# A change to a kernel

A Trainium2 kernel in raw Bass. Each change is traced through the code before it is run; then its result is given, and at the end why.

## The inputs

From the reference program:

~~~python
D_MODEL = 1024
BATCH = 1
SEQ = 512
DEPTH = 2
GRID_W = 64
NA_HEADS = 8
NA_HEAD_DIM = 64
NA_WIN_ROWS = 8
NA_WIN_COLS = 16
NA_W = NA_HEADS * NA_HEAD_DIM
RET_HEADS = 4
RET_QK_DIM = 128
RET_V_DIM = 256
RET_CHUNK = 128
RET_QK_W = RET_HEADS * RET_QK_DIM
RET_V_W = RET_HEADS * RET_V_DIM
ROPE_BASE = 10000.0
IN_SIZES = (NA_W, NA_W, NA_W, RET_QK_W, RET_QK_W, RET_V_W, RET_V_W, D_MODEL, D_MODEL)
IN_SPLITS = tuple(int(s) for s in np.cumsum(IN_SIZES)[:-1])
D_IN = int(sum(IN_SIZES))
D_FF = 2816
CONV_W = 3
PLE_DIM = 256
LN_EPS = 1e-5
GN_EPS = 1e-6
DEEPNORM_ALPHA = (2.0 * DEPTH) ** 0.25
DEEPNORM_BETA = (8.0 * DEPTH) ** -0.25
DEPTH_2 = 1
D_MIX = D_MODEL
D_POOL = D_MIX // 2
D_SSM = D_MIX - D_POOL
POOL_WINDOWS = (2, 4, 8, 16)
N_POOL_GROUPS = len(POOL_WINDOWS)
POOL_GROUP = D_POOL // N_POOL_GROUPS
SSM_GROUP = 16
N_SSM_GROUPS = D_SSM // SSM_GROUP
SSM_STATE = 64
D_FF_2 = -(-8 * D_MODEL // (3 * 256)) * 256
RMS_EPS = 1e-6
DT_MIN = 1e-3
DT_MAX = 1e-1
def setup_inputs(seed=0):
    out = dict(first_inputs(seed))
    for name, value in second_inputs(seed + 1).items():
        if name != "x":
            out[name + "_2"] = value
    return out
def setup_inputs(seed=0):
    import zlib
    import numpy as np
    out = dict(_drawn_inputs(seed))
    spreads = {}
    factors = {'na_rpb': 48.0,
     'ret_decay_b': 21.408,
     'w_branch_a': 5.518,
     'conv_b': 8.0,
     'norm_mix_2': 6.115,
     'pool_scale_2': 6.814,
     'lam_re_2': 64.0,
     'lam_im_2': 42.6,
     'log_dt_2': 43.52,
     'b_re_2': 60.344,
     'b_im_2': 60.392,
     'c_re_2': 59.288,
     'c_im_2': 59.08,
     'b_glu_2': 200.0,
     'norm_ffn_2': 16.581,
     'norm_final_2': 22.443,
     'ret_decay_f': 23.848,
     'ln1_b': 8.0,
     'ln2_b': 8.0}
    for name, (base, spread) in spreads.items():
        noise = np.random.default_rng([zlib.crc32(name.encode()), seed]).standard_normal(out[name].shape)
        drawn = base * np.exp(spread * noise) if base else spread * noise
        out[name] = __import__('jax').numpy.asarray(drawn.astype(out[name].dtype))
    for name, factor in factors.items():
        out[name] = (out[name] * factor).astype(out[name].dtype)
    return out
~~~

## The kernel

This version passes the check below. Parts that the changes do not touch are left out, as marked.

~~~python
import concourse.bass as bass
from concourse import mybir
from contextlib import ExitStack
F32 = mybir.dt.float32
F32R = mybir.dt.float32r
ALU = mybir.AluOpType
ACT = mybir.ActivationFunctionType
P = 128
T = 512
D = 1024
KT = D // P
DEPTH = 2
GRID_W, ROWS, WIN_ROWS, WIN_COLS = 64, 8, 8, 16
NA_HEADS, NA_DH = 8, 64
CB = GRID_W // 16
HB, HC = GRID_W // 8, 8
KEYS = 4 * HC * ROWS
RET_H, RET_DK, RET_DV = 4, 128, 256
# ... lines 19 to 55 left out
SG, SCH, SN = 32, 16, 64
# ... lines 57 to 80 left out
def build(nc, a, out):
    ctx = ExitStack()
    with ctx:
        at = [nc.sbuf_base]
        def place(name, shape, dt=F32, offset=None):
            size = 4
            for s in shape[1:]:
                size *= s
            if offset is None:
                offset, at[0] = at[0], at[0] + (size + 31) // 32 * 32
            return nc.alloc_sbuf_tensor_at(name, shape, dt, offset=offset)
# ... lines 92 to 101 left out
        ident = place("ident", [P, P])
# ... lines 103 to 116 left out
        masks = place("masks", [P, 3, KEYS])
        at[0] += 3 * (3 * P - KEYS) * 4
# ... lines 119 to 127 left out
        tmp_at = at[0]
# ... lines 129 to 134 left out
        s_t = place("s_t", [P, 8, KEYS], offset=z_at)
        pr_hi = place("pr_hi", [P, 4, T], F32R, offset=z_at)
        pr_lo = place("pr_lo", [P, 4, T], F32R, offset=z_at + 8192)
        bias = place("bias", [P, 2, KEYS], offset=z_at + 8192)
        bias_raw = place("bias_raw", [P, 2, 3 * P], offset=z_at + 12288)
        masks_raw = [place(f"masks_raw{i}", [P, 3, 3 * P], offset=o) for i, o in enumerate((a_at + 24576, z_at - KT * T * 4))]
        na_q, na_k = (place(f"na_{n}", [P, T], F32R, offset=tmp_at + 2048 * i) for i, n in enumerate("qk"))
        r_v_lo = place("r_v_lo", [P, 4, RET_DV], F32R, offset=tmp_at)
        na_v = place("na_v", [P, CB, P], offset=tmp_at + 4096)
        r_q, r_k = (place(f"r_{n}", [P, T], offset=tmp_at + 6144 + 2048 * i) for i, n in enumerate("qk"))
        r_lo = [place(f"r_{n}_lo", [P, T], F32R, offset=tmp_at + 6144 + 2048 * i) for i, n in enumerate("qk")]
        r_tmp = place("r_tmp", [P, T], offset=tmp_at + 10240)
        na_lo = [place(f"na_{n}_lo", [P, T], F32R, offset=tmp_at + 12288 + 2048 * i) for i, n in enumerate("qk")]
# ... lines 148 to 154 stand in the diff
        d_tab = place("d_tab", [P, 7 * P])
        d_next = place("d_next", [P, 7 * P], offset=z_at - 4096)
        d_next_tmp = place("d_next_tmp", [P, 7 * P], offset=z_at - 8192)
        m_tmp = [place(f"m_tmp{i}", [P, T], offset=z_at + 2048 * i) for i in range(2)]
        sq = [place(f"sq{i}", [P, T], offset=a_at + 8192 + 2048 * i) for i in range(4)]
        sq_out = [place(f"sq_out{i}", [P, T], offset=tmp_at + 2048 * i) for i in range(KT)]
# ... lines 161 to 214 left out
        states = [place(f"states{q}", [P, 2, 4, NB], offset=o)
                  for q, o in enumerate((a_at, a_at + 4096, a_at + 28672, xh_at + 28672))]
# ... lines 217 to 226 left out
        gn_st = place("gn_st", [P, 4, 6])
        gn_mv = place("gn_mv", [P, 4, 2])
        assert at[0] <= nc.sbuf_usable_end, (at[0], nc.sbuf_usable_end)
        psum = ctx.enter_context(nc.psum_tensor("psum", [P, 8, T], F32))
        bank = [psum[:, i, :] for i in range(8)]
# ... lines 232 to 237 stand in the diff
        landed = [sem(f"unit_landed{i}") for i in range(RING)]
        hi_done = sem("unit_hi_done")
        lo_done = sem("unit_lo_done")
        unit_used = sem("unit_used")
        mid_done = sem("mid_unit_result_done")
# ... lines 243 to 253 left out
        vt_done, v_ready = sem("v_turned"), sem("v_ready")
        dterm_copy, dtab_moved = sem("decay_rates_copied"), sem("decay_table_moved")
        dterm, dtab_ready = sem("decay_terms"), sem("decay_table_ready")
        score_done = sem("score_done")
        s_free = [sem(f"score_bank_free{i}") for i in range(2)]
        masked, nmax_ready = sem("scores_masked"), sem("neg_max_ready")
        exp_done, inv_ready, p_ready = sem("exp_done"), sem("row_inverse"), sem("probs_ready")
        pt_done, pt_ready, pv_done = sem("probs_turned"), sem("probs_t_ready"), sem("pv_done")
        ya_ready = sem("ya_ready")
        rope_in, rope_sin, rope_cos, rope_ready = (sem(f"rope_{n}") for n in ("in", "sin", "cos", "ready"))
        o_done, gn_stat, gn_aggr = sem("ret_out_done"), sem("gn_stats"), sem("gn_aggr")
        std_ready, ginv_ready, o_norm = sem("gn_std"), sem("gn_inv"), sem("ret_out_normed")
        ot_done, ot_read = sem("ret_out_turned"), sem("yb_ready")
# ... lines 267 to 308 left out
        def block_view(ap):
            return ap.rearrange("p (r b c) -> p b r c", r=ROWS, b=CB)
        def key_view(ap):
            return ap.rearrange("p (r b c) -> p b r c", r=ROWS, b=HB)
        def in_key_order(copy, dst, src, done):
            for n, (block, half) in enumerate(((0, 1), (1, 0), (1, 1), (2, 0))):
                part = src[:, :, block * P:(block + 1) * P].rearrange("p m (r h c) -> p m r h c", r=ROWS, h=2)[:, :, :, half, :]
                copy(dst[:, :, 64 * n:64 * n + 64].rearrange("p m (r c) -> p m r c", r=ROWS), part).then_inc(done, 1)
        def key_cols(j):
            return slice(64 if j == 0 else 0, 192 if j == CB - 1 else KEYS)
        def first_key(j):
            return min(max(128 * j - 64, 0), T - KEYS)
# ... lines 321 to 326 stand in the diff
            return 0 if j == 0 else 2 if j == CB - 1 else 1
        def free_before(L, r, i=0):
            return L * (LAYER_R // 2) + i + r // 2 + 1
        def after_result(L, r, i=0):
            return bank_free[r % 2], free_before(L, r, i) + 1
        @block.sync
        def _(sp):
# ... lines 334 to 346 left out
            for dst, src in ((ident, "ident"), (pick, "pick")):
# ... lines 348 to 382 left out
        def _(pool):
# ... lines 384 to 426 left out
            chans, by_state = slice(0, SP_T * SN), slice(SP_T * SN, LAM)
# ... lines 428 to 627 left out
            def b_powers():
# ... lines 629 to 631 left out
                for n, j in enumerate(range(BT - 2, -1, -1)):
# ... lines 633 to 698 left out
        def _(pe):
            def passes(dst, lhs, rhs, start, stop, swapped=False):
                for n, (i, j) in enumerate(((0, 0), (0, 1), (1, 0))):
                    mm = pe.matmul(dst, lhs[i], rhs[j], start=start and n == 0, stop=stop and n == 2)
                return mm
            def take_unit(L, u, i=0):
                pe.wait_ge(lo_done, L * LAYER_U + i + u + 1)
            def take_bank(L, r, i=0):
                pe.wait_ge(bank_free[r % 2], free_before(L, r, i))
                return U_BANK[r % 2]
            def wt(u, k):
                s = u % RING
                return w_hi[s][:, k, :], w_lo[s][:, k, :]
            def feature_unit(L, u, r, rhs, ui=0, ri=0, inside=lambda k: None):
                take_unit(L, u, ui)
                dst = take_bank(L, r, ri)
                for k in range(KT):
                    inside(k)
                    mm = passes(dst[:, :], wt(u, k), rhs(k), k == 0, k == KT - 1)
                mm.then_inc(unit_used, 1)
            def x_parts(k):
                return xh[:, k, :], xl[:, k, :]
# ... lines 721 to 725 left out
            def first_units(L, u, r, x_done, ui=0, ri=0, parts=x_parts, inside=lambda k: None, steps=range(2, KT + 2)):
                dst = [U_BANK[(r + i) % 2][:, :] for i in range(2)]
                for k in range(KT + 4):
                    inside(k)
                    second = [c for c in range(KT) if steps[c] == k]
                    for i, low, c in ((0, False, k), (0, True, k - 1), (1, False, second[0] if second else -1), (1, True, k - 4)):
                        if not 0 <= c < KT:
                            continue
                        if low:
                            if i == 0:
                                pe.wait_ge(x_lo, x_done + (c + 1))
                            mm = low_pass(dst[i], wt(u + i, c), parts(c), c == KT - 1)
                            if c == KT - 1:
                                mm.then_inc(unit_used, 1)
                        else:
                            if c == 0:
                                take_unit(L, u + i, ui)
                                take_bank(L, r + i, ri)
                            if i == 0:
                                pe.wait_ge(x_hi, x_done + (c + 1))
                            high_passes(dst[i], wt(u + i, c), parts(c), c == 0)
            def token_units(L, u, r, half, ui=0, ri=0):
                take_unit(L, u + half, ui)
                for b in range(4):
                    if half == 0 and b % 2 == 0:
                        take_bank(L, r + b // 2, ri)
                    dst = U_BANK[(r + b // 2) % 2][:, b % 2 * RET_DV:(b % 2 + 1) * RET_DV]
                    for k in range(4):
                        s = (u + half) % RING
                        w_pair = [x[s][:, 2 * k:2 * k + 2, :].rearrange("p f n -> p (f n)") for x in (w_hi, w_lo)]
                        c = 4 * half + k
                        mm = passes(dst, (xh[:, c, b * P:(b + 1) * P], xl[:, c, b * P:(b + 1) * P]), w_pair,
                                    c == 0 and b % 2 == 0, c == KT - 1 and b % 2 == 1)
                mm.then_inc(unit_used, 1)
# ... lines 760 to 785 stand in the diff
                    pe.wait_ge(pe_params_in, 32)
# ... lines 787 to 847 stand in the diff
                    pe.wait_ge(*after_result(L, r, ri))
                for n in range(4):
                    dst = (O_BANK if n < 2 else Y_BANK)[:, (n % 2) * RET_DV:(n % 2 + 1) * RET_DV]
                    if n == 2:
                        pe.wait_ge(ya_ready, it + 1)
                    for m in range(4):
                        mm = passes(dst, [v[:, m, n * P:(n + 1) * P] for v in (pr_hi, pr_lo)], [v[:, m, :] for v in (r_v, r_v_lo)],
                                    m == 0, m == 3)
                    mm.then_inc(o_done, 1)
# ... lines 857 to 863 stand in the diff
                    mm.then_inc(ot_done, 1)
                feature_unit(L, 11, 11, x_parts, ui, ri)
            def branches(L, i):
                ui, ri = i * 8, i * 5
                it = L * 2 + i
                for g in range(2):
                    feature_unit(L, BR0 + g, BR_R0 + g, x_parts, ui, ri)
                pe.wait_ge(br_lo, L * 3 + 1)
                for m in range(4):
                    u = BR0 + 2 + m // 2
                    if m % 2 == 0:
                        take_unit(L, u, ui)
                    dst = take_bank(L, BR_R0 + 2 + m, ri)
                    for k in range(4):
                        mm = passes(dst[:, :], wt(u, 4 * (m % 2) + k), (ya_hi[:, k, :], ya_lo[:, k, :]), k == 0, k == 3)
                    mm.then_inc(unit_used if m % 2 else mid_done, 1)
                pe.wait_ge(br_lo, L * 3 + 3)
                for m in range(4):
                    feature_unit(L, BR0 + 4 + m, BR_R0 + 6 + m, lambda k: (yb_hi[:, k, :], yb_lo[:, k, :]), ui, ri)
# ... lines 883 to 898 left out
            def square_sum(tile, first, last):
                for i in range(4):
                    mm = pe.matmul(S_BANK[1][32 * i:32 * i + 32, 0:P], mean_w[:, 0:32], tile[:, i * P:(i + 1) * P], start=first, stop=last)
# ... lines 902 to 908 left out
            def spread(n, rs):
                pe.wait_ge(lrstd, n + 1)
                for i in range(4):
                    mm = pe.matmul(S_BANK[0][:, i * P:(i + 1) * P], pick[:, i, :], rs[:, 0:P], start=True, stop=True)
# ... lines 913 to 921 left out
            def out_proj(L):
# ... lines 923 to 936 left out
                for m in range(KT):
                    feature_unit(L, OUT0 + m, OUT_R0 + m, merged_parts,
                                 inside=mean_inside if m == KT - 2 else squares_inside if m == KT - 1 else lambda k: None)
                def product(m):
                    for k in range(PLE_T):
                        mm = passes(PLE_BANK[m][:, :], wt(PLE0, PLE_T * m + k), (p_hi[:, k, :], p_lo[:, k, :]), k == 0, k == PLE_T - 1)
                    mm.then_inc(unit_used if m == 3 else mid_done, 1)
# ... lines 944 to 953 left out
                take_unit(L, PLE0)
# ... lines 955 to 959 left out
            def ple(L):
                first_units(L, PLE0 + 1, PLE_R0, (L * 2 + 1) * KT)
                for m in range(2, KT):
                    feature_unit(L, PLE0 + 1 + m, PLE_R0 + m, x_parts)
                take_unit(L, PLE0 + 9)
                for m in range(4):
                    pe.wait_ge(ple_term, L * KT + (m + 1))
                    for k in range(PLE_T):
                        mm = passes(PLE_BANK[m][:, :], wt(PLE0 + 9, PLE_T * m + k), (p_hi[:, k, :], p_lo[:, k, :]), k == 0, k == PLE_T - 1)
                    mm.then_inc(unit_used if m == 3 else mid_done, 1)
            def down(L, u0, r0, split, inside=lambda i: None):
                for m in range(KT):
                    dst = take_bank(L, r0 + m)
                    for k in range(FT):
                        i = m * FT + k
                        inside(i)
                        if i % UT == 0:
                            take_unit(L, u0 + i // UT)
                        if m == 0:
                            pe.wait_ge(*split(k))
                        mm = passes(dst[:, :], wt(u0 + i // UT, i % UT), (g_hi[:, k, :], g_lo[:, k, :]), k == 0, k == FT - 1)
                        if i % UT == UT - 1:
                            mm.then_inc(unit_used, 1)
                        elif k == FT - 1:
                            mm.then_inc(mid_done, 1)
            def conv_kernel(q):
                for c in range(2):
                    for m in range(4):
                        r0 = m * 2 * SCH
                        mm = pe.matmul(T_BANK[0][r0:r0 + 2 * SCH, q * 2 * SCH * BT:(q + 1) * 2 * SCH * BT], b_st[:, c, 4 * q + m, :],
# ... lines 990 to 1016 left out
            def mixer():
# ... lines 1018 to 1021 left out
                def in_unit(m, dst):
                    take_unit(MIX, MIN_U0 + m)
                    for k in range(KT):
                        mm = passes(dst[:, :], wt(MIN_U0 + m, k), xm_parts(k), k == 0, k == KT - 1)
                    mm.then_inc(unit_used, 1)
                def block_inputs(q):
# ... lines 1028 to 1030 left out
                    for j in range(BT):
                        for c in range(2):
                            for k in range(4):
                                r0 = k * 2 * SCH
                                mm = pe.matmul(V_BANKS[:, k, c * NB:(c + 1) * NB],
                                               w_b2[r0:r0 + 2 * SCH, j, c, q, :, :].rearrange("p h n -> p (h n)"),
                                               by_place(u_all[r0:r0 + 2 * SCH, 4 + q, :])[:, :, j],
                                               start=j == 0 and c == 0, stop=j == BT - 1 and c == 1)
                    mm.then_inc(v_done, 1)
                Y = (Y_BANK, O_BANK, V_BANKS[:, 0, :], V_BANKS[:, 1, :])
# ... lines 1041 to 1048 left out
                def from_state(q):
                    pe.wait_ge(state_re, q + 1)
                    pe.wait_ge(state_im, q + 1)
                    for j in range(BT):
                        for c in range(2):
                            for m in range(4):
                                r0 = m * 2 * SCH
                                mm = pe.matmul(by_place(Y[q][r0:r0 + 2 * SCH, :])[:, 1:NB, j], c_pow[:, 4 * q + m, c, j + 1, :],
# ... lines 1057 to 1064 left out
                def half_units(u0, r0, count, ready, parts, inside=lambda u: None, together=False):
                    for u in range(count):
                        take_unit(MIX, u0 + u)
# ... lines 1068 to 1070 left out
                        for h, k in order:
                            if k == 0:
                                take_bank(MIX, r0 + 2 * u + h)
                            pe.wait_ge(*ready(k))
                            mm = passes(U_BANK[(r0 + h) % 2][:, :], wt(u0 + u, 4 * h + k), parts(k), k == 0, k == SP_T - 1)
                            if k == SP_T - 1:
                                mm.then_inc(unit_used if h else mid_done, 1)
# ... lines 1078 to 1081 left out
                for u in range(3):
                    take_unit(MIX, MIN_U0 + u)
                dst = [take_bank(MIX, MIN_R0), take_bank(MIX, MIN_R0 + 1), Y_BANK]
                for k in range(KT + 1):
                    if k < KT:
                        pe.wait_ge(x_hi, n0 * KT + (k + 1))
                        for u in range(3):
                            high_passes(dst[u][:, :], wt(MIN_U0 + u, k), xm_parts(k), k == 0)
                    if k:
                        pe.wait_ge(x_lo, n0 * KT + k)
                        for u in range(3):
                            mm = low_pass(dst[u][:, :], wt(MIN_U0 + u, k - 1), xm_parts(k - 1), k == KT)
                            if k == KT:
                                mm.then_inc(unit_used, 1)
                variance(n0, sq_1)
                spread(n0, rstd_1)
                in_unit(3, O_BANK)
# ... lines 1099 to 1101 left out
                in_unit(4, take_bank(MIX, MIN_R0 + 4))
                convolve(0)
                block_inputs(1)
                in_unit(5, take_bank(MIX, MIN_R0 + 5))
                block_inputs(2)
                in_unit(6, take_bank(MIX, MIN_R0 + 6))
# ... lines 1108 to 1115 left out
                in_unit(7, take_bank(MIX, MIN_R0 + 7))
# ... lines 1117 to 1130 left out
                for m in range(2, 4):
                    feature_unit(MIX, GU_U0 + m, GU_R0 + m, x_parts)
                with pe.Fori(1, FT // 2) as j:
                    for m in range(4):
                        feature_unit(MIX, GU_U0 + m, GU_R0 + m, x_parts, j * 4, j * 2)
# ... lines 1136 to 1138 left out
            pe.sem_inc(unit_used, 1)
            pe.wait_ge(consts_set, 4)
            for L in range(DEPTH):
# ... lines 1142 to 1147 left out
                with pe.Fori(0, FT // 2) as j:
                    for m in range(4):
                        feature_unit(L, UP0 + m, UP_R0 + m, x_parts, j * 4, j * 2)
# ... lines 1151 to 1153 left out
        def _(act):
            copied = lambda dst, part: act.activation(dst, part, ACT.Copy)
            def round_ahead(L, u, i=0):
# ... lines 1157 to 1159 left out
                act.wait_ge(unit_used, L * LAYER_U + i + (u + 1))
                act.activation(w_hi[s][:, :, :], stage[s][:, :, :], ACT.Copy).then_inc(hi_done, 1)
            def unit_result(L, u, i=0):
                act.wait_ge(unit_used, L * LAYER_U + i + (u + 2))
            def attention(L, t):
                it = L * 4 + t
                ui = t * 12
                def copy_out(u, dst):
                    unit_result(L, u, ui)
                    act.activation(dst, U_BANK[u % 2][:, :], ACT.Copy).then_inc(rope_in, 1)
                def copy_blocks(u, dst, scale, blocks):
                    unit_result(L, u, ui)
                    return act.activation(dst.rearrange("p (b r c) -> p b r c", b=blocks.shape[1], r=ROWS), blocks, ACT.Copy, scale=scale)
                def ret_score_hi(m):
                    act.wait_ge(s_free[m % 2], it * 6 + (4 + m // 2 + 2))
                    act.activation(pr_hi[:, m, :], pr[m % 2][:, :], ACT.Copy).then_inc(pr_hi_s, 1)
                def exps(g):
                    act.wait_ge(nmax_ready, it * 2 + (g + 1))
                    for i in range(4 * g, 4 * g + 4):
# ... lines 1179 to 1189 stand in the diff
                act.wait_ge(unit_used, L * LAYER_U + t * 12 + 1)
                act.dma_start(bias_raw[:, :, :].rearrange("p h n -> p (h n)"),
                              a["bias"][bass.ds(it, 1)].rearrange("s p n -> p (s n)")).then_inc(bias_in, 16)
                copy_blocks(1, na_k[:, :], 1.0, key_view(U_BANK[1][:, :])).then_inc(na_hi, 1)
                round_ahead(L, 1, ui)
# ... lines 1195 to 1202 left out
                if L:
                    act.wait_ge(dtab_moved, L)
                act.activation(d_tab[:, :], d_tab[:, :], ACT.Exp).then_inc(dtab_ready, 1)
                act.wait_ge(vt_done, it + 1)
                act.activation(na_v[:, :, :].rearrange("p b n -> p (b n)"), O_BANK[:, :], ACT.Copy).then_inc(v_ready, 1)
# ... lines 1208 to 1233 stand in the diff
                    round_ahead(L, 7 + f, ui)
# ... lines 1235 to 1241 stand in the diff
                round_ahead(L, 9, ui)
                act.wait_ge(gn_aggr, it * 4 + 4)
                act.activation(gn_std, gn_mv[:, :, 1], ACT.Sqrt, bias=gn_eps[:, :]).then_inc(std_ready, 1)
                for g in range(3):
                    if g:
# ... lines 1247 to 1250 left out
            def branches(L, i):
# ... lines 1252 to 1260 left out
                for m in range(4):
                    round_ahead(L, BR0 + 4 + m, ui)
                    act.wait_ge(merged, it * 4 + (m + 1))
                    act.activation(merged_p[:, bass.ds(i * 4 + m, 1), :].rearrange("p s n -> p (s n)"),
                                   m_tmp[m % 2][:, :], ACT.Copy).then_inc(merged_hi, 1)
            def split_branch_inputs(L):
                act.wait_ge(ya_ready, L * 4 + 4)
                act.wait_ge(ot_read, L * 8 + 10)
                act.activation(ya_hi[:, :, :], ya[:, :, :], ACT.Copy).then_inc(br_hi, 1)
                for h in range(2):
                    act.activation(yb_hi[:, 4 * h:4 * h + 4, :], yb[:, 4 * h:4 * h + 4, :], ACT.Copy).then_inc(br_hi, 1)
# ... lines 1272 to 1286 left out
            def norm(L, which):
# ... lines 1288 to 1299 left out
                elif which:
                    act.wait_ge(dterm, (L * 4 + 4) * 3 + 3)
                    act.activation(d_tab[:, :], d_next[:, :], ACT.Copy).then_inc(dtab_moved, 1)
                else:
                    round_ahead(L, PLE0)
                def mixer_high(k):
                    act.wait_ge(x_ready, n * KT + (k + 1))
                    act.activation(xm_hi[:, k, :], z[:, k, :], ACT.Copy, scale=mpar[:, NORM_C + k:NORM_C + k + 1]).then_inc(x_hi, 1)
# ... lines 1308 to 1324 left out
            def up(L, j):
                it = L * FT + j * 2
                for c in range(2):
# ... lines 1328 to 1338 left out
                    act.activation(g_hi[:, bass.ds(j * 2 + c, 1), :].rearrange("p s n -> p (s n)"), conv_b[c][:, :],
                                   ACT.Copy).then_inc(g_hi_s, 1)
            def root(n, dst, ready):
                act.wait_ge(*ready)
                act.wait_ge(rms_set, 1)
                act.activation(dst[:, 0:P], S_BANK[1][:, 0:P], ACT.Sqrt, bias=rms_eps[:, :]).then_inc(lstd, 1)
# ... lines 1345 to 1349 left out
            def mixer():
# ... lines 1351 to 1353 left out
                def b_apart(j):
# ... lines 1355 to 1358 left out
                    for h in range(2):
                        act.activation(w_b2[:, j, :, :, h, :].rearrange("p c q n -> p (c q) n"),
                                       w_b[:, j, :, :, :].rearrange("p c q n -> p (c q) n"), ACT.Copy,
                                       scale=mpar[:, HALF_C + h:HALF_C + h + 1]).then_inc(wb_apart, 1)
                def pool_out(g):
                    scale = mpar[:, POOLS_C + g:POOLS_C + g + 1]
                    act.wait_ge(pool_done, g + 1)
                    bank = (Y_BANK, O_BANK, V_BANKS[:, 0, :], V_BANKS[:, 1, :])[g]
                    act.activation(mix_hi[:, g, :], bank[:, :], ACT.Copy, scale=scale).then_inc(mix_hi_s, 1)
                    act.activation(u_all[:, g, :], bank[:, :], ACT.Copy, scale=scale).then_inc(pool_scaled, 1)
                def gelu_high(q):
# ... lines 1370 to 1375 left out
                    act.activation(yg_hi[:, q, :], y, ACT.Copy).then_inc(yg_hi_s, 1)
# ... lines 1377 to 1386 left out
                for h in range(4):
                    act.activation(k_conv[:, :, :, h * 2 * SCH:(h + 1) * 2 * SCH].rearrange("p q k n -> p (q k) n"),
                                   T_BANK[0][:, 0:SP_T * BT * 2 * SCH].rearrange("p (a n) -> p a n", n=2 * SCH), ACT.Copy,
# ... lines 1390 to 1406 left out
                def ssm_high(m):
                    act.wait_ge(y_ssm, m + 1)
                    act.activation(mix_hi[:, SP_T + m, :], u_all[:, SP_T + m, :], ACT.Copy).then_inc(mix_hi_s, 1)
# ... lines 1410 to 1427 left out
                for m in range(KT):
# ... lines 1429 to 1431 left out
                    act.activation(xh[:, m, :], z[:, m, :], ACT.Copy,
                                   scale=mpar[:, NORM_C + KT + m:NORM_C + KT + m + 1]).then_inc(x_hi, 1)
                root(n0 + 1, rstd_2, (square_mean, 2))
                with act.Fori(0, FT // 2) as j:
                    for c in range(2):
# ... lines 1437 to 1442 left out
                        act.activation(g_hi[:, bass.ds(j * 2 + c, 1), :].rearrange("p s n -> p (s n)"), hidden[c][:, :],
                                       ACT.Copy).then_inc(gu_hi, 1)
# ... lines 1445 to 1459 left out
            act.activation(warm[:, :], ln_eps[:, :], ACT.Copy)
            def first_high(n):
                act.wait_ge(landed[n], 16)
                act.activation(w_hi[n][:, :, :], stage[n][:, :, :], ACT.Copy).then_inc(hi_done, 1)
# ... lines 1464 to 1471 left out
            for k in range(KT):
                if k < 2 or k % 2 == 0:
                    act.wait_ge(x_in[k if k < 2 else 1 + k // 2], 16)
                act.activation(xh[:, k, :], z[:, k, :], ACT.Copy).then_inc(x_hi, 1)
# ... lines 1476 to 1478 left out
            for L in range(DEPTH):
# ... lines 1480 to 1486 left out
                for k in range(KT):
                    round_ahead(L, OUT0 + k)
                    if k == 0:
                        act.wait_ge(p_in, L * 16 + 16)
                        act.activation(p_hi[:, :, :], p_raw[:, :, :], ACT.Copy).then_inc(p_hi_s, 1)
# ... lines 1492 to 1527 left out
        def _(dve):
            def unit_result(L, u, i=0):
                dve.wait_ge(unit_used, L * LAYER_U + i + (u + 2))
# ... lines 1531 to 1537 left out
            def attention(L, t, last=False):
                it = L * 4 + t
                ui, ri = t * 12, t * 6
                def after_score(n):
                    return s_free[n % 2], it * 6 + (n // 2 + 2)
                def mask_scores(p):
# ... lines 1544 to 1551 stand in the diff
                        cols = key_cols(i // 2)
                        dve.wait_ge(*after_score(i))
                        stand(dve, dve_passed)
                        dve.tensor_tensor_reduce(s_t[:, i, cols], s_t[:, i, cols], masks[:, mask_of(i // 2), cols], 1.0, -3.0e38,
                                                 ALU.add, ALU.max, row_max[:, i:i + 1]).then_inc(masked, 1)
                    add_bias(2 * p)
                    add_bias(2 * p + 1)
                    if p == 0:
                        dve.memset(s_t[:, 0:2, 0:64], 0.0)
                        dve.memset(s_t[:, 6:8, 192:KEYS], 0.0)
                    mask_row_max(2 * p)
                    mask_row_max(2 * p + 1)
                def negate_max(g):
                    dve.wait_ge(masked, it * 8 + (4 * g + 4))
                    dve.tensor_scalar(row_nmax[:, 4 * g:4 * g + 4], row_max[:, 4 * g:4 * g + 4], -1.0, None, ALU.mult)\
                        .then_inc(nmax_ready, 1)
                def normalise(g):
                    dve.wait_ge(exp_done, it * 8 + (4 * g + 4))
                    dve.reciprocal(row_inv[:, 4 * g:4 * g + 4], row_sum[:, 4 * g:4 * g + 4]).then_inc(inv_ready, 1)
                    dve.wait_ge(inv_ready, it * 2 + (g + 1))
                    for i in range(4 * g, 4 * g + 4):
                        s = s_t[:, i, key_cols(i // 2)]
                        dve.tensor_scalar(s, s, row_inv[:, i:i + 1], None, ALU.mult).then_inc(p_ready, 1)
                def rotate(k, x):
                    half = RET_DK // 2
                    r = 3 + k
                    dve.wait_ge(rope_in, it * 2 + (k + 1))
                    dve.tensor_tensor(r_tmp[0:half, :], U_BANK[r % 2][half:P, :], rope[0:half, 1, :], ALU.mult).then_inc(rope_sin, 1)
                    dve.tensor_tensor(r_tmp[half:P, :], U_BANK[r % 2][0:half, :], rope[half:P, 1, :], ALU.mult)\
                        .then_inc(bank_free[r % 2], 1)
                    dve.tensor_tensor(x[:, :], x[:, :], rope[:, 0, :], ALU.mult).then_inc(rope_cos, 1)
                    dve.wait_ge(bank_free[r % 2], free_before(L, r, ri) + 1)
                    dve.wait_ge(rope_sin, it * 2 + (k + 1))
                    dve.wait_ge(rope_cos, it * 2 + (k + 1))
                    dve.tensor_tensor(x[:, :], x[:, :], r_tmp[:, :], ALU.add).then_inc(rope_ready, 1)
                def na_low(i, hi, scale):
                    dve.wait_ge(na_hi, it * 2 + (i + 1))
                    blocks, n, view = (CB, P, block_view) if i == 0 else (HB, 64, key_view)
                    for b in range(blocks):
                        part = slice(b * n, (b + 1) * n)
                        op = dve.scalar_tensor_tensor(out=na_lo[i][:, part].rearrange("p (r c) -> p r c", r=ROWS),
                                                      in0=view(U_BANK[i][:, :])[:, b], scalar=scale,
                                                      in1=hi[:, part].rearrange("p (r c) -> p r c", r=ROWS).bitcast(F32),
                                                      op0=ALU.mult, op1=ALU.subtract)
                    op.then_inc(bank_free[i], 1)
                na_low(0, na_q, NA_DH ** -0.5)
                na_low(1, na_k, 1.0)
                dve.wait_ge(masks_set, L * 4 + 4)
# ... lines 1600 to 1611 stand in the diff
                    dve.wait_ge(rope_hi, it * 2 + (k + 1))
                    dve.tensor_tensor(r_lo[k][:, :], x[:, :], r_hi[k][:, :].bitcast(F32), ALU.subtract).then_inc(rope_lo, 1)
                for r in (5, 6):
                    dve.wait_ge(rv_hi, it * 2 + (r - 4))
                    blocks = slice(2 * (r - 5), 2 * (r - 4))
                    dve.tensor_tensor(r_v_lo[:, blocks, :].rearrange("p n c -> p (n c)"), U_BANK[r % 2][:, :],
                                      r_v[:, blocks, :].rearrange("p n c -> p (n c)").bitcast(F32), ALU.subtract)\
                        .then_inc(bank_free[r % 2], 1)
# ... lines 1620 to 1626 stand in the diff
                    dve.wait_ge(pr_hi_s, it * 4 + (m + 1))
                    dve.tensor_tensor(pr_lo[:, m, :], pr[m % 2][:, :], pr_hi[:, m, :].bitcast(F32), ALU.subtract).then_inc(pr_lo_s, 1)
                decay_scores(0)
                decay_scores(1)
                decayed_low(0)
# ... lines 1632 to 1644 left out
                def o_tile(n):
                    return (O_BANK if n < 2 else Y_BANK)[:, (n % 2) * RET_DV:(n % 2 + 1) * RET_DV]
# ... lines 1647 to 1656 left out
                for n in range(4):
                    dve.tensor_scalar(o_n[:, n, :], o_tile(n), gn_mv[:, n, 0:1], gn_inv[:, n:n + 1], ALU.subtract, ALU.mult)\
                        .then_inc(o_norm, 1)
                for f in range(2):
                    dve.wait_ge(ot_done, it * 2 + (f + 1))
                    dve.tensor_tensor(yb[:, bass.ds(t * 2 + f, 1), :].rearrange("p s n -> p (s n)"), T_BANK[f][:, :],
                                      sg[:, f, :], ALU.mult).then_inc(ot_read, 1)
                if not last:
                    decay_table(it + 1, d_tab, d_tmp)
            def split_branch_inputs(L):
                dve.wait_ge(br_hi, L * 3 + 1)
                dve.tensor_tensor(ya_lo[:, :, :], ya[:, :, :], ya_hi[:, :, :].bitcast(F32), ALU.subtract).then_inc(br_lo, 1)
                for h in range(2):
                    dve.wait_ge(br_hi, L * 3 + (2 + h))
                    q = slice(4 * h, 4 * h + 4)
                    dve.tensor_tensor(yb_lo[:, q, :], yb[:, q, :], yb_hi[:, q, :].bitcast(F32), ALU.subtract).then_inc(br_lo, 1)
            def branches(L, i):
                ui, ri = i * 8, i * 5
# ... lines 1675 to 1684 left out
                for m in range(4):
# ... lines 1686 to 1688 left out
                    dve.wait_ge(bank_free[r % 2], free_before(L, r, ri) + 1)
# ... lines 1690 to 1802 left out
            def residual_down(L):
# ... lines 1804 to 1818 left out
                def centre_early():
                    dve.wait_ge(mean_done, n + 1)
                    for c, k in enumerate(DOWN_ORDER):
# ... lines 1822 to 1852 left out
            def last_norm(n):
# ... lines 1854 to 1856 left out
                for k in range(KT):
                    g = mpar[:, NORM_C + 2 * KT + k:NORM_C + 2 * KT + k + 1]
                    dve.scalar_tensor_tensor(out=out_t[:, k, :], in0=z[:, k, :], scalar=g, in1=S_BANK[0][:, :],
# ... lines 1860 to 1952 left out
            def mixer():
# ... lines 1954 to 1957 left out
                dve.tensor_copy(rms_sb[:, :], S_BANK[0][:, :]).then_inc(rms_copied, 1)
                dve.wait_ge(rms_copied, 1)
                for m in range(SP_T):
                    src = (*U_BANK, Y_BANK, O_BANK)[m]
# ... lines 1962 to 1971 left out
                Y = (Y_BANK, O_BANK, V_BANKS[:, 0, :], V_BANKS[:, 1, :])
# ... lines 1973 to 2041 left out
                dve.tensor_copy(rms_sb[:, :], S_BANK[0][:, :]).then_inc(rms_copied, 1)
# ... lines 2043 to 2066 left out
            for b in range(2):
                dve.sem_inc(s_free[b], 1)
            dve.sem_inc(ot_read, 2)
            dve.sem_inc(o_norm, 4)
# ... lines 2071 to 2174 left out
def layout(inp):
# ... lines 2176 to 2189 left out
    rows, cols = np.arange(ROWS), np.arange(16)
    dr = rows[None, :] - rows[:, None] + WIN_ROWS - 1
    dc = 16 * np.arange(3)[None, :, None] - 16 + cols[None, None, :] - cols[:, None, None] + WIN_COLS - 1
# ... lines 2193 to 2195 left out
    a["ident"] = np.eye(P, dtype=f32)
    a["pick"] = np.repeat((np.arange(P)[:, None] == 32 * np.arange(4)).astype(f32)[:, :, None], P, 2)
    half = RET_DK // 2
# ... lines 2199 to 2204 left out
    for m, j in enumerate((0, 1, CB - 1)):
        q = 16 * j + cols
        first = np.clip(q - WIN_COLS // 2, 0, GRID_W - WIN_COLS)
        key = 16 * (j - 1) + 16 * np.arange(3)[:, None] + cols[None, :]
# ... lines 2209 to 2234 left out
    cols = [feature_major(v) for v in (inp["norm_mix_2"][0], inp["norm_ffn_2"][0], inp["norm_final_2"], inp["pool_scale_2"][0],
                                       inp["d_skip_2"][0].reshape(-1), inp["b_glu_2"][0])]
    a["mpar"] = np.concatenate(cols + [(part // SCH % 2 == np.arange(2)).astype(f32),
# ... lines 2238 to 2251 left out
~~~

## The check

Each version is built for the chip and then run in the instruction-level simulator with its race detector on. The run must end, and the outputs must be finite and agree with the reference within bounds. A version can fail by a data race, a semaphore race, a deadlock, NaN or inf, wrong values, a read of memory that it has not written, or a refusal by the build. The simulator fills memory that was never written with NaN and refuses most reads of bytes that still belong to an earlier tile.

## Change 1, to the kernel above

~~~diff
--- before.py
+++ after.py
@@ -148,7 +148,7 @@
         r_v = place("r_v", [P, 4, RET_DV], F32R, offset=tmp_at + 12288)
         r_hi = [place(f"r_{n}_hi", [P, T], F32R, offset=tmp_at + 16384 + 2048 * i) for i, n in enumerate("qk")]
         sg = place("sg", [P, 2, T], offset=tmp_at + 16384)
-        pt = place("pt", [P, 2, KEYS], offset=tmp_at + 20480)
+        pt = place("pt", [P, 8, KEYS], offset=tmp_at + 20480)
         o_n = place("o_n", [P, 4, RET_DV], offset=tmp_at + 23552)
         pr = [place(f"pr{i}", [P, T], offset=tmp_at + 23552 + 2048 * i) for i in range(2)]
         d_tmp = place("d_tmp", [P, 7 * P], offset=tmp_at + 23552)
@@ -232,6 +232,7 @@
         U_BANK, S_BANK, T_BANK, Y_BANK, O_BANK = bank[0:2], bank[2:4], bank[4:6], bank[6], bank[7]
         V_BANKS = psum[:, 2:6, :]
         PLE_BANK = (*T_BANK, Y_BANK, O_BANK)
+        R_SCORE = (*S_BANK, *T_BANK)
         SQ_BANK = (T_BANK[1], Y_BANK)
         C_BANK, R_BANK, SHIFT_BANK = S_BANK[0], S_BANK[0], S_BANK[1]
         LN_SQ, LN_SHIFT = U_BANK[0][:, 0:P], S_BANK[1][:, 0:P]
@@ -321,6 +322,8 @@
         def score_cols(j):
             cols, ahead = key_cols(j), first_key(j) - (128 * j - 64)
             return slice(cols.start - ahead, cols.stop - ahead)
+        def score_tile(j, hh):
+            return (S_BANK if j < 2 else T_BANK)[hh][:, j % 2 * KEYS:(j % 2 + 1) * KEYS]
         def key_chunks(j):
             return (slice(0, P), j), (slice(P, KEYS), (j + 1) % CB)
         def mask_of(j):
@@ -760,26 +763,21 @@
             def attention(L, t):
                 it = L * 4 + t
                 ui, ri = t * 12, t * 6
-                def take_score(n):
-                    if n // 2 == 1:
-                        pe.wait_ge(ot_read, it * 2 + (n % 2 + 1))
-                        return T_BANK[n % 2]
-                    pe.wait_ge(s_free[n % 2], it * 6 + (n // 2 + 1))
-                    return S_BANK[n % 2]
-                def scores(j):
+                def scores():
                     for r in range(2):
                         pe.wait_ge(*after_result(L, r, ri))
-                    cols = slice(0, KEYS)
-                    keys = slice(first_key(j), first_key(j) + KEYS)
-                    dst = [take_score(2 * j + hh) for hh in range(2)]
-                    for n, (a_, b_) in enumerate(((0, 0), (0, 1), (1, 0))):
-                        q, k = (na_q, na_lo[0])[a_], (na_k, na_lo[1])[b_]
-                        for hh in range(2):
-                            r0 = hh * NA_DH
-                            mm = pe.matmul(dst[hh][:, cols], q[r0:r0 + NA_DH, j * P:(j + 1) * P], k[r0:r0 + NA_DH, keys],
-                                           start=n == 0, stop=n == 2)
-                            if n == 2:
-                                mm.then_inc(score_done, 1)
+                        pe.wait_ge(s_free[r], it * 6 + 1)
+                        pe.wait_ge(ot_read, it * 2 + (r + 1))
+                    for j in range(CB):
+                        keys = slice(first_key(j), first_key(j) + KEYS)
+                        for n, (a_, b_) in enumerate(((0, 0), (0, 1), (1, 0))):
+                            q, k = (na_q, na_lo[0])[a_], (na_k, na_lo[1])[b_]
+                            for hh in range(2):
+                                r0 = hh * NA_DH
+                                mm = pe.matmul(score_tile(j, hh), q[r0:r0 + NA_DH, j * P:(j + 1) * P], k[r0:r0 + NA_DH, keys],
+                                               start=n == 0, stop=n == 2)
+                                if n == 2:
+                                    mm.then_inc(score_done, 1)
                 def turn_v():
                     pe.wait_ge(*after_result(L, 2, ri))
                     pe.wait_ge(o_norm, it * 4 + 4)
@@ -787,61 +785,47 @@
                     for c in range(CB):
                         mm = pe.transpose(O_BANK[:, c * P:(c + 1) * P], r_tmp[:, c * P:(c + 1) * P], ident[:, :])
                     mm.then_inc(vt_done, 1)
-                def turn_probs(i):
-                    j = i // 2
-                    if i < 2:
-                        pe.wait_ge(ot_read, it * 2 + (i + 1))
+                def turn_probs(j):
+                    if j < 2:
+                        for hh in range(2):
+                            pe.wait_ge(s_free[hh], it * 6 + 5)
                     else:
-                        pe.wait_ge(pt_ready, it * 8 + (i - 1))
-                    pe.wait_ge(p_ready, it * 8 + (i + 1))
-                    for cols, slot in key_chunks(j):
-                        mm = pe.transpose(T_BANK[i % 2][:, cols], s_t[:, i, cols], ident[:, :])
+                        pe.wait_ge(pt_ready, it * CB + (j - 1))
+                    pe.wait_ge(p_ready, it * 8 + (2 * j + 2))
+                    for hh in range(2):
+                        for cols, slot in key_chunks(j):
+                            mm = pe.transpose(T_BANK[j % 2][:, hh * KEYS + cols.start:hh * KEYS + cols.stop], s_t[:, 2 * j + hh, cols],
+                                              ident[:, :])
                     mm.then_inc(pt_done, 1)
-                def pv(j):
-                    if j == 0:
-                        pe.wait_ge(o_norm, it * 4 + 4)
-                        pe.wait_ge(v_ready, it + 1)
-                    pe.wait_ge(pt_ready, it * 8 + (2 * j + 2))
-                    for m, (cols, slot) in enumerate(key_chunks(j)):
-                        for hh in range(2):
-                            r0 = hh * NA_DH
-                            mm = pe.matmul(Y_BANK[r0:r0 + NA_DH, j * P:(j + 1) * P], na_v[:, slot, r0:r0 + NA_DH],
-                                           pt[:, hh, cols], start=m == 0, stop=m == 1)
-                            if m:
-                                mm.then_inc(pv_done, 1)
+                def pv():
+                    pe.wait_ge(o_norm, it * 4 + 4)
+                    pe.wait_ge(v_ready, it + 1)
+                    pe.wait_ge(pt_ready, it * CB + CB)
+                    for j in range(CB):
+                        for m, (cols, slot) in enumerate(key_chunks(j)):
+                            for hh in range(2):
+                                r0 = hh * NA_DH
+                                mm = pe.matmul(Y_BANK[r0:r0 + NA_DH, j * P:(j + 1) * P], na_v[:, slot, r0:r0 + NA_DH],
+                                               pt[:, 2 * j + hh, cols], start=m == 0, stop=m == 1)
+                    mm.then_inc(pv_done, 1)
                 first_units(L, 0, 0, L * 2 * KT, ui, ri, steps=(1, 2, 3, 4, 5, 7, 8, 9) if L else range(2, KT + 2))
                 feature_unit(L, 2, 2, x_parts, ui, ri)
-                scores(0)
-                scores(1)
+                scores()
                 turn_v()
                 feature_unit(L, 3, 3, x_parts, ui, ri)
-                scores(2)
-                take_unit(L, 4, ui)
-                unit_4 = take_bank(L, 4, ri)
-                for k in range(KT - 1):
-                    passes(unit_4[:, :], wt(4, k), x_parts(k), k == 0, False)
+                feature_unit(L, 4, 4, x_parts, ui, ri)
                 turn_probs(0)
                 turn_probs(1)
-                scores(3)
-                passes(unit_4[:, :], wt(4, KT - 1), x_parts(KT - 1), False, True).then_inc(unit_used, 1)
-                pv(0)
+                token_units(L, 5, 5, 0, ui, ri)
                 turn_probs(2)
                 turn_probs(3)
-                token_units(L, 5, 5, 0, ui, ri)
-                pv(1)
-                turn_probs(4)
-                turn_probs(5)
                 token_units(L, 5, 5, 1, ui, ri)
-                pv(2)
-                turn_probs(6)
-                turn_probs(7)
+                pv()
                 pe.wait_ge(rope_lo, it * 2 + 2)
                 for m in range(4):
-                    dst = O_BANK if m == 2 else take_score(8 + m)
-                    passes(dst[:, :], [v[1][:, m * P:(m + 1) * P] for v in (r_hi, r_lo)], [v[0][:, :] for v in (r_hi, r_lo)],
+                    passes(R_SCORE[m][:, :], [v[1][:, m * P:(m + 1) * P] for v in (r_hi, r_lo)], [v[0][:, :] for v in (r_hi, r_lo)],
                            True, True).then_inc(score_done, 1)
                 feature_unit(L, 7, 7, x_parts, ui, ri)
-                pv(3)
                 feature_unit(L, 8, 8, x_parts, ui, ri)
                 pe.wait_ge(pr_lo_s, it * 4 + 4)
                 for r in (5, 6):
@@ -857,7 +841,6 @@
                 feature_unit(L, 9, 9, x_parts, ui, ri)
                 feature_unit(L, 10, 10, x_parts, ui, ri)
                 for f in range(2):
-                    pe.wait_ge(pt_ready, it * 8 + (7 + f))
                     pe.wait_ge(o_norm, it * 4 + 8)
                     for n in range(4):
                         mm = pe.transpose(T_BANK[f][:, n * P:(n + 1) * P], o_n[:, n, f * P:(f + 1) * P], ident[:, :])
@@ -1179,11 +1162,10 @@
                         s = s_t[:, i, key_cols(i // 2)]
                         act.activation(s, s, ACT.Exp, bias=row_nmax[:, i:i + 1], accum_out=row_sum[:, i:i + 1])\
                             .then_inc(exp_done, 1)
-                def probs_t(i):
-                    act.wait_ge(pt_done, it * 8 + (i + 1))
-                    if i >= 2:
-                        act.wait_ge(pv_done, it * 8 + (i - 1))
-                    act.activation(pt[:, i % 2, :], T_BANK[i % 2][:, 0:KEYS], ACT.Copy).then_inc(pt_ready, 1)
+                def probs_t(j):
+                    act.wait_ge(pt_done, it * CB + (j + 1))
+                    act.activation(pt[:, 2 * j:2 * j + 2, :].rearrange("p h n -> p (h n)"), T_BANK[j % 2][:, :], ACT.Copy)\
+                        .then_inc(pt_ready, 1)
                 copy_blocks(0, na_q[:, :], NA_DH ** -0.5, block_view(U_BANK[0][:, :])).then_inc(na_hi, 1)
                 round_ahead(L, 0, ui)
                 act.wait_ge(x_lo, (L * 2 + 1) * KT)
@@ -1208,26 +1190,22 @@
                 exps(0)
                 round_ahead(L, 3, ui)
                 copy_out(3, r_q[:, :])
+                exps(1)
                 round_ahead(L, 4, ui)
+                copy_out(4, r_k[:, :])
                 probs_t(0)
                 probs_t(1)
-                copy_out(4, r_k[:, :])
-                exps(1)
-                probs_t(2)
-                probs_t(3)
                 round_ahead(L, 5, ui)
                 for k, x in enumerate((r_q, r_k)):
                     act.wait_ge(rope_ready, it * 2 + (k + 1))
                     act.activation(r_hi[k][:, :], x[:, :], ACT.Copy).then_inc(rope_hi, 1)
-                probs_t(4)
-                probs_t(5)
+                probs_t(2)
+                probs_t(3)
                 round_ahead(L, 6, ui)
                 unit_result(L, 6, ui)
                 for r in (5, 6):
                     act.activation(r_v[:, 2 * (r - 5):2 * (r - 4), :].rearrange("p n c -> p (n c)"), U_BANK[r % 2][:, :], ACT.Copy)\
                         .then_inc(rv_hi, 1)
-                probs_t(6)
-                probs_t(7)
                 for m in range(4):
                     ret_score_hi(m)
                 for f in range(2):
@@ -1235,7 +1213,7 @@
                     unit_result(L, 7 + f, ui)
                     act.activation(sg[:, f, :], U_BANK[(7 + f) % 2][:, :], ACT.Sigmoid).then_inc(sig_ready, 1)
                     if f == 0:
-                        act.wait_ge(pv_done, it * 8 + 8)
+                        act.wait_ge(pv_done, it + 1)
                         act.activation(ya[:, bass.ds(t, 1), :].rearrange("p s (r b c) -> p (s r) b c", r=ROWS, b=CB),
                                        Y_BANK[:, :].rearrange("p (b r c) -> p r b c", b=CB, r=ROWS), ACT.Copy)\
                             .then_inc(ya_ready, 1)
@@ -1544,8 +1522,8 @@
                     dve.wait_ge(bias_set, it * 4 + 4)
                     def add_bias(i):
                         cols = key_cols(i // 2)
-                        dve.wait_ge(score_done, it * 12 + (i + 1))
-                        dve.tensor_tensor(s_t[:, i, cols], (T_BANK if i // 2 == 1 else S_BANK)[i % 2][:, score_cols(i // 2)],
+                        dve.wait_ge(score_done, it * 12 + (i // 4 * 4 + i % 2 + 3))
+                        dve.tensor_tensor(s_t[:, i, cols], score_tile(i // 2, i % 2)[:, score_cols(i // 2)],
                                           bias[:, i % 2, cols], ALU.add)\
                             .then_inc(s_free[i % 2], 1)
                     def mask_row_max(i):
@@ -1600,12 +1578,12 @@
                 mask_scores(0)
                 mask_scores(1)
                 negate_max(0)
+                mask_scores(2)
+                mask_scores(3)
+                negate_max(1)
                 normalise(0)
-                mask_scores(2)
                 dve.wait_ge(cos_sin_in, L * 16 + 16)
                 rotate(0, r_q)
-                mask_scores(3)
-                negate_max(1)
                 rotate(1, r_k)
                 normalise(1)
                 for k, x in enumerate((r_q, r_k)):
@@ -1620,7 +1598,7 @@
                 dve.wait_ge(dtab_ready, it + 1)
                 def decay_scores(m):
                     dve.wait_ge(score_done, it * 12 + (9 + m))
-                    dve.scalar_tensor_tensor(out=pr[m % 2][:, :], in0=(O_BANK if m == 2 else S_BANK[m % 2])[:, :], scalar=RET_DK ** -0.5,
+                    dve.scalar_tensor_tensor(out=pr[m % 2][:, :], in0=R_SCORE[m][:, :], scalar=RET_DK ** -0.5,
                                              in1=d_tab[:, (3 - m) * P:(7 - m) * P], op0=ALU.mult, op1=ALU.mult)\
                         .then_inc(s_free[m % 2], 1)
                 def decayed_low(m):
~~~

### Trace

1. Hunks in order.
- `pt` grows from [P, 2, KEYS] to [P, 8, KEYS] at `tmp_at + 20480`.
- New `R_SCORE` = banks 2, 3, 4, 5.
- New `score_tile(j, hh)`: banks 2/3 for j<2, banks 4/5 for j≥2, column half j%2.
- PE: `take_score` removed; `scores()` does all blocks; `turn_probs(j)` does two heads into `T_BANK[j % 2]`; one `pv()` after unit 6; retention scores go to `R_SCORE` with no bank wait.
- PE: `pt_ready` wait before the `o_n` transposes removed.
- ACT: `probs_t(j)` copies a whole bank; its `pv_done` wait removed; calls reordered.
- ACT: `pv_done` wait becomes `it + 1`.
- DVE: `add_bias` count and source changed; masks moved ahead of `normalise(0)`; `decay_scores` reads `R_SCORE[m]`.

2. Bytes of `pt`. KEYS = 4·8·8 = 256, so 1024 B per slot, 8192 B in all: `tmp_at` + 20480 to 28672 (before: to 22528). It now covers `o_n` (23552 to 27648), `pr[0]`, `pr[1]` (23552 to 27648) and `d_tmp` (23552 to 27136). Slots 3 to 6 overlap them: `probs_t(1)` writes 22528 to 24576, `probs_t(2)` 24576 to 26624, `probs_t(3)` 26624 to 28672. The size of the tmp area is in lines left out, so 27648 to 28672 cannot be placed.

3. `pt` against `pr`. `decay_scores(0)` writes `pr[0]` after `score_done` ≥ it·12+9, incremented by a retention matmul issued after `pv()`. The Trainium skill, "TensorE: Matmul & The Clock Gate", states that matmuls start and end in program order, so `pv()` has read `pt` by then. In the other direction, the next trip's `probs_t` waits `pt_done`, which follows `p_ready` from DVE, and `pr` was last read by `ret_score_hi` (gated by `pr_hi_s`) and `decayed_low` (gated through `pr_lo_s`, which PE waits on). Ordered.

4. `pt` against `o_n`. DVE writes `o_n` after `o_done`, later on PE than `pv()`. The PE transposes of `o_n` precede the next `pt_done` increment on PE. Both directions closed by PE order.

5. `pt` against `d_tmp`. `decay_table(it + 1, d_tab, d_tmp)` runs on DVE at the end of trip it; its body is left out. On trip it+1 ACT does `act.activation(d_tab, d_tab, ACT.Exp)` after waits in omitted lines 1195 to 1202, before `probs_t(1)`; `dterm` counts three per table elsewhere (`(L * 4 + 4) * 3 + 3`). Also `pt_done` follows `p_ready` from DVE instructions that sit behind waits on later DVE increments (`masked`, `inv_ready`). That places `probs_t(1)` behind DVE work issued after `decay_table`; the exact closing wait is not printed.

6. Score banks. PE order of `score_done`: j=0 gives 1, 2; j=1 gives 3, 4; j=2 gives 5, 6; j=3 gives 7, 8. Blocks j=0 and j=1 share a bank. `add_bias` waits `i // 4 * 4 + i % 2 + 3`: i=0→3, 1→4, 2→3, 3→4, 4→7, 5→8, 6→7, 7→8. So each read of a bank waits for both blocks in it: bank 2 is complete at 3, bank 3 at 4, bank 4 at 7, bank 5 at 8. No PE write remains in a bank being read. The second `start` in a bank: per the Trainium skill, "PSUM — Partial Sum Buffer", it clears bits, not data, and the j=0 group (n=0..2) has finished. The two heads are row tiles 0 and 64 and go to different banks by `[hh]`.

7. Entry waits of `scores()`. `s_free[r]` starts at 1 and gains 6 per trip (4 `add_bias`, 2 `decay_scores`), so `it * 6 + 1` means all of the previous trip's reads, including `decay_scores(2)`, `(3)` on banks 4, 5. `ot_read` starts at 2; `it * 2 + (r + 1)` is the old T_BANK wait: it=0 gives 1, 2; it=1 gives 3, 4, the two reads of trip 0. Matches.

8. `turn_probs`. j<2 waits `s_free[hh]` ≥ it·6+5 = 1+4 reads, so `add_bias(4..7)` have left banks 4 and 5. `p_ready` ≥ 2, 4, 6, 8 covers both heads. j=2 waits `pt_ready` ≥ it·4+1, j=3 ≥ it·4+2: the copy out of the same bank. All 512 columns are written by four transposes, and `probs_t` reads `T_BANK[j % 2][:, :]` fully written, fp32 into 512 contiguous `pt` elements. The edge columns of `s_t` come from the memsets, which stay inside `mask_scores(0)`, several self-waits ahead of `p_ready`.

9. Retention scores without `take_score`. The removed waits were `s_free` ≥ it·6+5 (m=0,1) and +6 (m=3). Banks 2, 3: PE already waited it·6+5 in `turn_probs(0)`. Banks 4, 5: `pv()` waited `pt_ready` ≥ it·4+4, so all four copies are done. Each m has its own bank, so `decay_scores(0)` at count 9 reads bank 2 while PE writes banks 3 to 5. `ret_score_hi` counts 6, 6, 7, 7 are unchanged.

10. `o_n` transposes. The removed `pt_ready` wait is subsumed by `pv()`. New readers of banks 4, 5 include `decay_scores(2)`, `(3)`; PE waits `pr_lo_s` ≥ it·4+4, and `decayed_low(3)` waits `pr_hi_s`, which follows `s_free` ≥ it·6+7. Covered before the transposes.

11. `pv`. One increment per trip on the last matmul; ACT waits `it + 1`. `pt` slots are distinct, so the removed `pv_done` wait in `probs_t` is needed only across trips, where `pt_done` follows the earlier `pv()` on PE. Y_BANK groups per head sit in different quadrants, and m=0,1 of one j finish before the next `start`. Y_BANK is reused for n=2 after `ya_ready`.

12. Deadlock check, trip 0. DVE: masks 0–3 need `score_done` ≤ 8, which PE gives before unit 3. `negate_max(1)` then feeds ACT `exps(1)`, placed after `copy_out(3)` (unit 3, whose bank was freed by `na_low(1)`). `normalise(0)` needs `exps(0)`. `rotate(0)`, `rotate(1)` need `copy_out(3)`, `(4)`; unit 4 needs bank 0 freed after unit 2 (omitted lines). `round_ahead(L, 4)` needs `unit_used` ≥ 5, that is unit 3 done. PE `turn_probs(0)`, `(1)` need only `normalise(0)`; `probs_t(0)`, `(1)` follow. `token_units(…, 0)` needs both banks freed by the rotates, and unit 5. `round_ahead(L, 5)` needs unit 4 done; `round_ahead(L, 6)` needs unit 5 done, both ahead of it on PE. `turn_probs(2)`, `(3)` need `normalise(1)`, after `exps(1)`. `pv()` needs `probs_t(3)`, issued before ACT's `unit_result(L, 6)`. No cycle appears.

13. `s_t` against `bias`. `s_t` spans z_at to +8192, `bias` starts at +8192; `pr_hi` over `s_t` is written after retention scores, behind all `turn_probs` on PE. Unaffected by the reorder.

14. Weighing. Counts on `score_done`, `s_free`, `pt_done`, `pt_ready`, `pv_done` agree on trips 0, 1 and by stride through trip 7. The riskiest new access is `probs_t(1..3)` writing over `d_tmp`, `pr`, `o_n`; `pe.wait_ge(p_ready, it * 8 + (2 * j + 2))` and PE order close it. The extra 1024 B past 27648 is the residual risk. The forecast is a pass.

Verdict before the run: it passes the check (chance of passing: 77 in 100).

### Result

The version failed with a data race.

~~~text
RaceCondition: Single-core race (core 0)
WRITE(r_tmp_108) without proper synchronization with prior op READ(r_tmp_108) which is DVE instruction #74, but this WRITE is only synchronized with DVE instructions through #73.
Prior Instruction I-9694 : DVE TensorTensor wait:S[rope_cos]>=R[DVE_tmp_9580] out=[dt.float32@r_q_104_set:[[512, 128], [1, 512]]] in=[dt.float32@r_q_104_set:[[512, 128], [1, 512]], dt.float32@r_tmp_108_set:[[512, 128], [1, 512]]] op=AluOpType.add  update:S[rope_ready]++1
Current Instruction I-9696 : DVE TensorTensor wait:S[rope_in]>=R[DVE_tmp_9587] out=[dt.float32@r_tmp_108_set:[[512, 64], [1, 512]]] in=[dt.float32@psum_set+262144:[[4096, 64], [1, 512]], dt.float32@rope_75_set+512:[[1024, 64], [1, 512]]] op=AluOpType.mult  update:S[rope_sin]++1
~~~

## Trying a fix

The current instruction, I-9696, waits `rope_in`, writes 64 partitions of `r_tmp` and increments `rope_sin`: it is the first multiply of `rotate(1, r_k)`. The prior one, I-9694, is DVE instruction #74: the closing add of `rotate(0, r_q)`, which reads `r_tmp` and increments `rope_ready`. Synchronization reaches only #73. Formerly `mask_scores(3)` and `negate_max(1)` stood between the rotations; their waits on later DVE increments, such as `masked`, also covered the add. The change moves them ahead of `normalise(0)` and leaves `rotate(1, r_k)` directly behind. `rope_in` comes from ACT and says nothing of that add. A repair can wait for `rope_ready` ≥ it·2+1 before the second rotation writes. Placed inside `rotate`, it holds whatever stands between the calls. Across trips, the mask waits still separate the rotations.

~~~diff
--- before.py
+++ after.py
@@ -1555,4 +1555,6 @@
                     r = 3 + k
                     dve.wait_ge(rope_in, it * 2 + (k + 1))
+                    if k:
+                        dve.wait_ge(rope_ready, it * 2 + k)
                     dve.tensor_tensor(r_tmp[0:half, :], U_BANK[r % 2][half:P, :], rope[0:half, 1, :], ALU.mult).then_inc(rope_sin, 1)
                     dve.tensor_tensor(r_tmp[half:P, :], U_BANK[r % 2][0:half, :], rope[half:P, 1, :], ALU.mult)\
~~~

Each earlier trip adds two to `rope_ready`, and `rotate(0, r_q)` adds one, so it·2+1 is exactly its closing add. That add precedes the wait on DVE and depends on nothing behind it, so no deadlock arises. The second increment follows the wait. The remaining risk is a later fault hidden by this stop: the larger `pt` beyond 27648 bytes, or its overlap with `d_tmp`, whose users are partly left out. Chance of passing: 77 in 100.

The patched version passed the check.

The run confirms that waiting on `rope_ready` clears the report and that nothing else fails the check; the patched version was not run on a chip. The patch cures the fault with one edge at the second rotation. All of the change stays; only the freedom of the two rotations to overlap on `r_tmp` goes. Moving `normalise(0)` between them, with its wait on `inv_ready`, is another place to mend, untried.

## Why change 1 failed

The deciding rule comes from the message: to the check, queue order on DVE does not order a write after a read; a wait or an explicit drain must.

Harm on a chip was not run. The Trainium skill, "VectorE: DVE Perf Modes", gives a model in which a Vector instruction whose PSUM input starts in another quadrant than the last PSUM input starts only when every earlier Vector instruction has finished. The last PSUM read of `rotate(0, r_q)` starts at partition 0 and the first of `rotate(1, r_k)` at partition 64, so by that model this write would be held behind the add. The check does not count such a hold as order, and the kernel should not rest on it.

The trace in hindsight. No step visited `r_tmp`. Step 1 noted "masks moved ahead of `normalise(0)`" and step 12 looked at the rotates only for deadlock: "`rotate(0)`, `rotate(1)` need `copy_out(3)`, `(4)`". It was assumed without checking that the moved calls took no needed order with them. The printed body of `rotate` shows both calls using `r_tmp`, with no DVE wait on `rope_ready`.

Step 14 therefore named the wrong riskiest access; the `pt` overlap drew no report and the patched version keeps it. The counts of steps 2 and 6 to 11 recount correctly. In step 12, `round_ahead(L, 5)` waits for `unit_used` ≥ 6 with a start of 1, unit 4 done, as stated.

To carry over. When calls are moved out from between two calls on one engine in raw Bass, check the pair that becomes adjacent for a shared scratch buffer, and find the wait that orders the second call's first write after the first call's last read; a moved call's wait on the engine's own semaphore may have been that order.
